# A change to a kernel

A Trainium2 kernel in Tile for eight cores. Each change is traced through the code before it is run; then its result is given, and at the end why.

## The reference

~~~python
import jax, jax.numpy as jnp
from jax import lax
import numpy as np
D_MODEL = 1024
BATCH = 1
SEQ = 2048
DEPTH = 1
N_META = 16
MIX_WIDTH = 2 * D_MODEL
DN_HEAD_DIM = 128
DN_WIDTH = D_MODEL
DN_HEADS = DN_WIDTH // DN_HEAD_DIM
DN_CONV = 4
CHUNK = 64
SC_WIDTH = MIX_WIDTH - DN_WIDTH
SC_CONV = 3
EPS = 1e-6
SPLITS = (
    3 * DN_WIDTH,
    4 * DN_WIDTH,
    4 * DN_WIDTH + DN_HEADS,
    4 * DN_WIDTH + 2 * DN_HEADS,
    4 * DN_WIDTH + 2 * DN_HEADS + SC_WIDTH,
    4 * DN_WIDTH + 2 * DN_HEADS + 2 * SC_WIDTH,
    4 * DN_WIDTH + 2 * DN_HEADS + 3 * SC_WIDTH,
)
IN_COLS = 4 * DN_WIDTH + 2 * DN_HEADS + 4 * SC_WIDTH
kernel_name = "hymba_gdn_shortconv_hybrid"
def rmsnorm(x, gain):
    xf = x.astype(jnp.float32)
    y = xf * lax.rsqrt(jnp.mean(xf * xf, axis=-1, keepdims=True) + EPS)
    return (y * gain.astype(jnp.float32)).astype(x.dtype)
def l2norm(x):
    return x * lax.rsqrt(jnp.sum(x * x, axis=-1, keepdims=True) + EPS)
def causal_dwconv(x, w):
    K = w.shape[0]
    L = x.shape[1]
    xp = jnp.pad(x, ((0, 0), (K - 1, 0), (0, 0)))
    y = xp[:, 0:L, :] * w[0]
    for j in range(1, K):
        y = y + xp[:, j:j + L, :] * w[j]
    return y
def chunk_gated_delta_rule(q, k, v, g, beta):
    Bsz, L, H, dk = q.shape
    dv = v.shape[-1]
    N = L // CHUNK
    def to_chunks(t):
        t = t.reshape((Bsz, N, CHUNK, H) + t.shape[3:])
        return jnp.moveaxis(t, 3, 1)
    q, k, v, g, beta = (to_chunks(t) for t in (q, k, v, g, beta))
    g = jnp.cumsum(g, axis=-1)
    idx = jnp.arange(CHUNK)
    causal = idx[:, None] >= idx[None, :]
    strict = idx[:, None] > idx[None, :]
    decay = jnp.exp(jnp.where(causal, g[..., :, None] - g[..., None, :], -jnp.inf))
    kk = jnp.einsum('bhnid,bhnjd->bhnij', k, k)
    a_low = jnp.where(strict, beta[..., :, None] * kk * decay, 0.0)
    tmat = a_low + jnp.eye(CHUNK, dtype=a_low.dtype)
    u = lax.linalg.triangular_solve(tmat, v * beta[..., None], left_side=True, lower=True, unit_diagonal=True)
    w = lax.linalg.triangular_solve(tmat, k * (beta * jnp.exp(g))[..., None], left_side=True, lower=True, unit_diagonal=True)
    qk = jnp.einsum('bhnid,bhnjd->bhnij', q, k) * decay
    q_dec = q * jnp.exp(g)[..., None]
    g_last = g[..., -1]
    k_dec = k * jnp.exp(g_last[..., None] - g)[..., None]
    xs = tuple(jnp.moveaxis(t, 2, 0) for t in (u, w, qk, q_dec, k_dec, jnp.exp(g_last)))
    def step(S, inp):
        u_c, w_c, qk_c, qd_c, kd_c, gl_c = inp
        v_new = u_c - jnp.einsum('bhcd,bhde->bhce', w_c, S)
        o = jnp.einsum('bhcd,bhde->bhce', qd_c, S) + jnp.einsum('bhij,bhje->bhie', qk_c, v_new)
        S = S * gl_c[..., None, None] + jnp.einsum('bhcd,bhce->bhde', kd_c, v_new)
        return S, o
    S0 = jnp.zeros((Bsz, H, dk, dv), jnp.float32)
    _, o = lax.scan(step, S0, xs)
    o = jnp.moveaxis(o, 0, 2)
    return jnp.moveaxis(o, 1, 3).reshape(Bsz, L, H, dv)
def hybrid_layer(x, norm_g, w_in, dn_conv_w, dn_A_log, dn_dt_bias, dn_out_g, sc_conv_w, w_out):
    Bsz, L, _ = x.shape
    f32 = jnp.float32
    h = rmsnorm(x, norm_g)
    p = h @ w_in
    qkv, dn_z, dn_a, dn_b, sc_b, sc_c, sc_h, sc_z = jnp.split(p, SPLITS, axis=-1)
    qkv = jax.nn.silu(causal_dwconv(qkv, dn_conv_w)).astype(f32)
    q, k, v = jnp.split(qkv, 3, axis=-1)
    q = l2norm(q.reshape(Bsz, L, DN_HEADS, DN_HEAD_DIM)) * (DN_HEAD_DIM ** -0.5)
    k = l2norm(k.reshape(Bsz, L, DN_HEADS, DN_HEAD_DIM))
    v = v.reshape(Bsz, L, DN_HEADS, DN_HEAD_DIM)
    g = -jnp.exp(dn_A_log.astype(f32)) * jax.nn.softplus(dn_a.astype(f32) + dn_dt_bias.astype(f32))
    beta = jax.nn.sigmoid(dn_b.astype(f32))
    pad_front = (-N_META) % CHUNK
    pad_back = (-(pad_front + L)) % CHUNK
    def padt(t):
        return jnp.pad(t, ((0, 0), (pad_front, pad_back)) + ((0, 0),) * (t.ndim - 2))
    o = chunk_gated_delta_rule(padt(q), padt(k), padt(v), padt(g), padt(beta))[:, pad_front:pad_front + L]
    o = rmsnorm(o, dn_out_g) * jax.nn.silu(dn_z.astype(f32).reshape(Bsz, L, DN_HEADS, DN_HEAD_DIM))
    o_dn = o.reshape(Bsz, L, DN_WIDTH).astype(x.dtype)
    y = sc_b * causal_dwconv(sc_c * sc_h, sc_conv_w)
    o_sc = (y * jax.nn.silu(sc_z)).astype(x.dtype)
    mix = jnp.concatenate([o_dn, o_sc], axis=-1)
    return x + mix @ w_out
def setup_float32(seed: int = 0) -> dict:
    key = jax.random.key(0)
    ks = jax.random.split(key, 12)
    x = jax.random.normal(ks[0], (BATCH, SEQ, D_MODEL), jnp.float32)
    meta_tokens = jax.random.normal(ks[1], (N_META, D_MODEL), jnp.float32)
    norm_g = 1.0 + 0.02 * jax.random.normal(ks[2], (DEPTH, D_MODEL), jnp.float32)
    w_in = jax.random.normal(ks[3], (DEPTH, D_MODEL, IN_COLS), jnp.float32) * (D_MODEL ** -0.5)
    dn_conv_w = jax.random.normal(ks[4], (DEPTH, DN_CONV, 3 * DN_WIDTH), jnp.float32) * (DN_CONV ** -0.5)
    dn_A_log = jnp.log(jax.random.uniform(ks[5], (DEPTH, DN_HEADS), jnp.float32, 1.0, 16.0))
    dt = jnp.exp(jax.random.uniform(ks[6], (DEPTH, DN_HEADS), jnp.float32, np.log(1e-3), np.log(1e-1)))
    dn_dt_bias = dt + jnp.log(-jnp.expm1(-dt))
    dn_out_g = 1.0 + 0.02 * jax.random.normal(ks[7], (DEPTH, DN_HEAD_DIM), jnp.float32)
    sc_conv_w = jax.random.normal(ks[8], (DEPTH, SC_CONV, SC_WIDTH), jnp.float32) * (SC_CONV ** -0.5)
    w_out = jax.random.normal(ks[9], (DEPTH, MIX_WIDTH, D_MODEL), jnp.float32) * (MIX_WIDTH ** -0.5)
    final_g = 1.0 + 0.02 * jax.random.normal(ks[10], (D_MODEL,), jnp.float32)
    return {"x": x, "meta_tokens": meta_tokens, "norm_g": norm_g, "w_in": w_in,
            "dn_conv_w": dn_conv_w, "dn_A_log": dn_A_log, "dn_dt_bias": dn_dt_bias,
            "dn_out_g": dn_out_g, "sc_conv_w": sc_conv_w, "w_out": w_out, "final_g": final_g}
def reference_float32(x, meta_tokens, norm_g, w_in, dn_conv_w, dn_A_log, dn_dt_bias, dn_out_g, sc_conv_w, w_out, final_g):
    Bsz = x.shape[0]
    meta = jnp.broadcast_to(meta_tokens[None].astype(x.dtype), (Bsz, N_META, D_MODEL))
    h = jnp.concatenate([meta, x], axis=1)
    for l in range(DEPTH):
        h = hybrid_layer(h, norm_g[l], w_in[l], dn_conv_w[l], dn_A_log[l], dn_dt_bias[l],
                         dn_out_g[l], sc_conv_w[l], w_out[l])
    return rmsnorm(h[:, N_META:], final_g)
_drawn_inputs = setup_float32
def setup_float32(seed=0):
    import zlib
    import numpy as np
    out = dict(_drawn_inputs(seed))
    spreads = {}
    factors = {'meta_tokens': 3.271, 'norm_g': 2.956, 'dn_out_g': 7.781, 'final_g': 2.921}
    for name, (base, spread) in spreads.items():
        noise = np.random.default_rng([zlib.crc32(name.encode()), seed]).standard_normal(out[name].shape)
        drawn = base * np.exp(spread * noise) if base else spread * noise
        out[name] = __import__('jax').numpy.asarray(drawn.astype(out[name].dtype))
    for name, factor in factors.items():
        out[name] = (out[name] * factor).astype(out[name].dtype)
    return out
def setup_inputs():
    return {k: jnp.asarray(v).astype(jnp.bfloat16) for k, v in setup_float32(0).items()}
def reference(**inputs):
    out = reference_float32(**{k: v.astype(jnp.float32) for k, v in inputs.items()})
    return jax.tree.map(lambda v: v.astype(jnp.bfloat16), out)
~~~

## The kernel

This version passes the check below. Parts that the changes do not touch are left out, as marked.

~~~python
import numpy as np
import ml_dtypes
import concourse.bass as bass
from concourse import mybir
from concourse.libnrt import PhysicalAddress, physical_to_logical_core_id
from concourse.replica_groups import get_dma_mask_from_physical
BF = mybir.dt.bfloat16
F32 = mybir.dt.float32
ALU = mybir.AluOpType
ACTF = mybir.ActivationFunctionType
GROUP = [list(range(8))]
D = 1024
NM = 16
NT = 17
POS = NT * 128
EPS = 1e-6
# ... lines 17 to 20 left out
def _consts():
    i = np.arange(128)
    ident = np.eye(128, dtype=np.float32)
    cum = (i[:, None] <= i[None, :]).astype(np.float32)
    strict = np.where(i[None, :] > i[:, None], 0.0, NEG).astype(np.float32)
    incl = np.where(i[None, :] >= i[:, None], 0.0, NEG).astype(np.float32)
    m1t = ((i[None, :] == i[:, None] + 1) & (i[:, None] % 2 == 0)).astype(np.float32)
    lev = []
    for b in LEVELS[:-1]:
        kb, ib = i[:, None] // b, i[None, :] // b
        lev.append(((kb + 1 == ib) & (kb % 2 == 0)).astype(np.float32))
    bf = np.concatenate([ident, strict, incl, m1t] + lev, axis=1)
    return bf.astype(ml_dtypes.bfloat16), cum
# ... lines 34 to 40 stand in the diff
        self.chains.append([prio, 0.0, None, gen])
    def run(self):
        while self.chains:
            ok = []
            for c in self.chains:
                if c[2] is not None and c[2] in self.ev:
                    c[1] = max(c[1], self.ev[c[2]])
                    c[2] = None
                if c[2] is None:
                    ok.append(c)
# ... lines 51 to 61 left out
            if r[0] == "wait":
# ... lines 63 to 83 left out
def kernel(tc, ins, outs):
    nc = tc.nc
    out = outs[0]
    V, S, P, T = nc.vector, nc.scalar, nc.gpsimd, nc.tensor
    x, w_in, w_out = ins["x"], ins["w_in"], ins["w_out"]
    pid = nc.partition_id()
# ... lines 90 to 99 left out
    ):
        xo = big.tile([128, 2, D], BF, name="xo")
        nc.sync.dma_start(out=xo[:, 0, :], in_=x[0, bass.ds(pid * 128, 128), :])
        C = big.tile([128, cbf.shape[1]], BF, name="C")
# ... lines 104 to 107 left out
        ident = C[:, 0:128]
# ... lines 109 to 115 left out
        wqkv = big.tile([128, 3, 8, 128], BF, name="wqkv", tag="wqkv")
# ... lines 117 to 133 left out
        ones1 = big.tile([128, 1], BF, name="ones1")
        V.memset(ones1[:], 1.0)
        mhalf = big.tile([128, 4], F32, name="mhalf")
        V.memset(mhalf[:], -0.5)
        eb = big.tile([128, 1], F32, name="eb")
        V.memset(eb[:], EPS)
        hm = big.tile([128, 8, 128], BF, name="hm", tag="hm")
# ... lines 141 to 144 left out
        def rsq(a):
            p, n = a.shape
            P.tensor_scalar(a, a, EPS, None, ALU.add)
            P.tensor_tensor(a, a, mhalf[0:p, 0:n], ALU.pow)
        def stats(src, n):
            ss = work.tile([128, 1], F32, name="ss", bufs=3)
            xs = work.tile([128, D], BF, name="xs", tag="xs", bufs=3)
# ... lines 152 to 154 left out
        def scaled(src, n, st):
            xs, ss = st
# ... lines 157 to 162 left out
        def bank(shape, name):
            tag = BT[bank_n[0] % 6]
            bank_n[0] += 1
            return ps.tile(shape, F32, name=name, tag=tag, bufs=2)
        def transp(xs, n, k0, k1):
            pt = bank([128, 4, 128], "pt")
# ... lines 169 to 178 left out
        pp = ps.tile([128, 24], F32, name="pp", tag="s", bufs=1)
# ... lines 180 to 185 left out
        sp = big.tile([128, 2, NT], F32, name="sp")
        def exchange(dst, src):
            with tc.collective(replica_groups=GROUP, shared_outs=[dst], sems=1) as cc:
                cc.remote_dma_broadcast_einops(dst, src, remote_sem=cc.sems[0], rearrange="R p S c -> S p R c")
                cc.wait_inc(cc.sems[0], 16, acquire=[dst])
        bc = []
        xss = {0: xs0}
        with tc.collective(replica_groups=GROUP, shared_outs=[hx[0][:], hx[1][:]], sems=len(PIECES)) as cc:
            for n, (i, k0, k1) in enumerate(PIECES):
                if i not in xss:
                    xss[i] = scaled(xo[:, i, :], 128, st1)
                pt = transp(xss[i], 128, k0, k1)
                V.tensor_tensor(hmine[i][:, k0:k1, :], pt[:, 0:k1 - k0, :],
                                gT[:, k0:k1].unsqueeze(2).to_broadcast([128, k1 - k0, 128]), ALU.mult)
                cc.remote_dma_broadcast_einops(
                    hx[i][:, :, k0:k1, :].rearrange("p r k t -> p r (k t)"),
                    hmine[i][:, k0:k1, :].rearrange("p k t -> p (k t)"),
                    remote_sem=cc.sems[n], repeat="R p c -> S p R c")
                bc.append(cc.last_trigger)
# ... lines 205 to 210 stand in the diff
        for k in range(8):
            T.matmul(pt[:, k, :], lhsT=xs[:NM, k * 128:(k + 1) * 128], rhs=ident[0:NM, 0:NM], start=True, stop=True)
        V.tensor_tensor(hm[:, :, 112:128], pt[:], gT[:].unsqueeze(2).to_broadcast([128, 8, NM]), ALU.mult)
        pab = ps.tile([128, 3, 16], F32, name="pab", tag="o", bufs=1)
        for i in range(3):
            for k in range(8):
                T.matmul(pab[:, i, :], lhsT=hmine[i][:, k, :] if i < 2 else hm[:, k, :], rhs=wab[:, k, :], start=(k == 0), stop=(k == 7))
        V.tensor_copy(abm[:].rearrange("p s i h -> p i h s"), pab[:].rearrange("p i (h s) -> p i h s", h=2))
        exchange(abr[:].rearrange("p r i h -> p r (i h)"), abm[:].rearrange("p s i h -> p s (i h)"))
        def params():
            pp = ps.tile([128, 24], F32, name="pp2", tag="s", bufs=1)
# ... lines 222 to 228 stand in the diff
        def late(o, i_, n=2):
            after(nc.sync.dma_start(out=o, in_=i_), bc[n])
        cum = big.tile([128, 128], F32, name="cum")
        late(cum[:], cf32_d[:, :])
        wz = big.tile([128, 8, 128], BF, name="wz")
        late(wz[:], wv[:, :, bass.ds(pid * 128 + 3072, 128)], 4)
        wsc = big.tile([128, 4, 8, 128], BF, name="wsc")
        for s in (1, 2, 0, 3):
            late(wsc[:, s], wv[:, :, bass.ds(pid * 128 + 4112 + s * 1024, 128)], 4)
        late(C[:, 512:], cbf_d[:, 512:], 4)
        wo = big.tile([128, 16, D], BF, name="wo")
# ... lines 240 to 242 left out
        fg = big.tile([128, D], BF, name="fg")
        late(fg[:], ins["final_g"][:].unsqueeze(0).to_broadcast([128, D]), 4)
        qk = big.tile([128, 2, POS], BF, name="qk")
        vT = big.tile([128, POS], BF, name="vT")
        P.memset(qk[:, :, 0:112], 0.0)
        P.memset(vT[:, 0:112], 0.0)
        pre = [big.tile([128, 3 + NM + 2048], BF, name=f"pre{s}", tag=f"pre{s}") for s in range(3)]
        for s in range(3):
            P.memset(pre[s][:, 0:3], 0.0)
        G = big.tile([128, 2, NT], F32, name="G")
        g = big.tile([128, NT], F32, name="g")
        def gates_g():
            for h, sc, bi in ((0, 1.0, hdf[:, 1:2]), (1, -1.0, 0.0)):
                S.activation(sp[:, h, 0:1], abr[:, 0, 2, h:h + 1], ACTF.Softplus, scale=sc, bias=bi)
                S.activation(sp[:, h, 1:17].rearrange("p (i r) -> p r i", i=2), abr[:, :, 0:2, h], ACTF.Softplus, scale=sc, bias=bi)
            V.tensor_scalar(g[:], sp[:, 0, :], na[:], None, ALU.mult)
        def gates_cum():
            pg = ps.tile([128, 2, NT], F32, name="pg", tag="s", bufs=1)
# ... lines 261 to 267 stand in the diff
            return hx[w // 2][:, 4 * (w % 2):4 * (w % 2) + 4, k, :]
        def gproj(w, wi, dst_ps):
            for k in range(8):
                rhs = hm[:, k, 112:128] if wi == 0 else rhs_of(wi, k)
                T.matmul(dst_ps, lhsT=w[:, k, :], rhs=rhs, start=(k == 0), stop=(k == 7))
                if wi:
                    yield (0.263, ())
            if wi == 0:
                yield (0.2, ())
        def drain(gen):
            for _ in gen:
# ... lines 279 to 295 stand in the diff
                if wi:
# ... lines 297 to 308 stand in the diff
                if not one:
                    lag.remove(one)
        def squares(wi):
            t0, n = span(wi)
            lo, hi = (0, 128) if wi == 0 else (112 + t0, 112 + t0 + n)
# ... lines 314 to 324 stand in the diff
            drain(gproj(wz, wi, pz[:]))
            S.activation(zs[:, 512 * (wi - 1):512 * wi], pz[:], ACTF.Silu)
        pend = []
        pms = {}
        for n, (i, k0, k1) in enumerate(PIECES[:3]):
            if n == 2:
                params()
                pm0 = ps.tile([128, 3, 16], F32, name="pm0", tag="s", bufs=1)
                for s in (2, 1, 0):
                    drain(gproj(wqkv[:, s], 0, pm0[:, s, :]))
            for wi in (1, 2):
                for s in (2, 1, 0):
                    if k0 == 0:
                        pms[wi, s] = bank([128, 512], "pm")
                    for k in range(k0, k1):
                        T.matmul(pms[wi, s][:], lhsT=wqkv[:, s, k, :], rhs=rhs_of(wi, k), start=(k == 0), stop=(k == 7))
        gates_g()
        for s in (2, 1, 0):
            conv(0, s, pm0[:, s, :])
# ... lines 344 to 413 stand in the diff
                pb = fbank("pb")
# ... lines 415 to 482 stand in the diff
            V.tensor_scalar(e[:, 0, :], e[:, 0, :], -0.5 * float(np.log(128.0)), None, ALU.add)
# ... lines 484 to 490 stand in the diff
            S.activation(s2[:], e[:, 1, :], ACTF.Exp)
            V.tensor_scalar(s2[:], s2[:], -1.0, None, ALU.mult)
# ... lines 493 to 509 stand in the diff
                self.gi, self.cs, self.n = gi, cs, len(cs)
                self.np = 0
            def t(self, name):
                return name if self.n > 1 else name + "_0"
            @property
            def b(self):
# ... lines 516 to 522 left out
            def ps(self, shape, name):
                if self.n > 1:
                    return ps.tile(shape, F32, name=name, tag="dA" if self.gi % 2 else "dB", bufs=2)
                self.np += 1
                return ps.tile(shape, F32, name=name, tag="so"[self.np % 2], bufs=1)
        def chain(G_):
# ... lines 529 to 564 stand in the diff
                pk = dp([128, 2, 256], "pk")
                for m in range(h, h + m2):
                    c = cs[m]
                    T.matmul(pk[:, m - h, :], lhsT=qk[:, 1, c * 128:(c + 1) * 128], rhs=qk[:, :, c * 128:(c + 1) * 128],
                             start=True, stop=True)
                V.scalar_tensor_tensor(nT[:, h:h + m2, :], pk[:, 0:m2, 128:256], -1.0, D1[:, h:h + m2, :], ALU.mult, ALU.mult)
                V.tensor_tensor(kq[:, h:h + m2, 1, :], pk[:, 0:m2, 0:128], D2[:, h:h + m2, :], ALU.mult)
                yield (0.26, [("D", 0.35), ("D", 0.35)] if h or n == 1 else (), [] if h or n == 1 else [("D", 0.7)])
            nTb = {}
            def mask(b, eng):
                nTb[b] = work.tile([128, n, 128], BF, name="nTb", tag=G_.t("nTb"), bufs=6 if n > 1 else 3)
                eng.tensor_tensor(nTb[b][:], nT[:], levm[b].unsqueeze(1).to_broadcast([128, n, 128]), ALU.mult)
            XX = work.tile([128, 2, n, 128], BF, name="XX", tag=G_.t("XX"), bufs=G_.b)
            V.tensor_tensor(XX[:, 1, 0:n, :], nT[:, 0:n, :], m1t.unsqueeze(1).to_broadcast([128, n, 128]), ALU.mult)
            V.tensor_tensor(XX[:, 1, 0:n, :], XX[:, 1, 0:n, :], ident.unsqueeze(1).to_broadcast([128, n, 128]), ALU.add)
            yield ("bg", f"init{G_.gi}", [("D", 0.34 * f), ("D", 0.34 * f)])
            mask(2, V)
            yield ("bg", f"m{G_.gi}_2", [("D", 0.34 * f)])
            mask(4, V)
            yield ("bg", f"m{G_.gi}_4", [("D", 0.34 * f)])
            mask(8, P)
            yield ("bg", f"m{G_.gi}_8", [("P", 1.1 * f)])
            vn = work.tile([128, n, 2, 128], BF, name="vn", tag=G_.t("vn"), bufs=G_.b)
            for h in range(0, n, 2):
                m2 = min(2, n - h)
                pt = dp([128, 2, 256], "ptk")
                for m in range(h, h + m2):
# ... lines 592 to 599 stand in the diff
            yield ("wait", f"init{G_.gi}")
            px = dp([128, 4, 128], "px")
            for m in range(n):
                T.matmul(px[:, m, :], lhsT=XX[:, 1, m, :], rhs=ident, start=True, stop=True)
            S.copy(XX[:, 0, 0:n, :], px[:, 0:n, :])
            yield (0.26 * f, [("A", 0.48 * f)])
            vX0 = XX[:]
            for b in LEVELS:
                if n == 1 and b >= NM:
                    break
                nb = 64 // b
                Y = yfull[b, G_.gi % 2]
# ... lines 612 to 618 left out
                else:
                    yield ("wait", f"m{G_.gi}_{b}")
# ... lines 621 to 627 left out
                pz = dp([128, 2, 4, 64], "pz2")
# ... lines 629 to 638 left out
                src = pz[:, :, 0:n, :].rearrange("p s c (m b) -> p s (c m) b", b=b)
# ... lines 640 to 651 left out
            for h in range(0, n, 2):
                m2 = min(2, n - h)
                pa = dp([128, 2, 256], "pa")
                for m in range(h, h + m2):
                    T.matmul(pa[:, m - h, :], lhsT=uw[:, m, 1, :], rhs=kq[:, m, :, :], start=True, stop=True)
                S.copy(at[:, h:h + m2, :], pa[:, 0:m2, 0:128])
                V.tensor_tensor(qe[:, h:h + m2, :], pa[:, 0:m2, 128:256],
                                qd[:, h * 128:(h + m2) * 128].rearrange("p (c d) -> p c d", d=128), ALU.add)
                yield (0.26, [("A", 0.34)], [("D", 0.34)])
            G_.kq, G_.uw, G_.at, G_.qe = kq, uw, at, qe
            yield ("sig", f"uw{G_.gi}")
        Sbs = {}
# ... lines 664 to 670 stand in the diff
                        T.matmul(pS, lhsT=G_.kq[:, m, 0, :], rhs=G_.uw[:, m, 0, :], start=True, stop=(c == 0))
# ... lines 672 to 684 stand in the diff
                m = m0 + j
                T.matmul(po[:, j, :], lhsT=G_.kq[:, m, 1, :], rhs=G_.uw[:, m, 0, :], start=True, stop=False)
                T.matmul(po[:, j, :], lhsT=G_.qe[:, m, :], rhs=Sbs[c0 + j][:], start=False, stop=True)
            so = work.tile([128, 2], F32, name="so", bufs=4)
            og = work.tile([128, 2, 128], BF, name="og", bufs=3)
            for j in range(w):
                S.activation(og[:, j, :], po[:, j, :], ACTF.Square, scale=float(128 ** -0.5), accum_out=so[:, j:j + 1])
            yield (0.13 * w, [("A", 0.25 * w)])
            rsq(so[:, 0:w])
            yield (0, [("P", 0.8)])
            for j in range(w):
                S.activation(og[:, j, :], po[:, j, :], ACTF.Copy, scale=so[:, j:j + 1])
            yield (0, [("A", 0.25 * w)])
# ... lines 698 to 709 stand in the diff
                yield from one
        g0 = Grp(0, [0])
        gs = [Grp(1 + i, list(range(1 + 4 * i, 5 + 4 * i))) for i in range(4)]
        def chain2(a, b):
# ... lines 714 to 729 stand in the diff
~~~

## The check

Each version is built for the chip and then run in the instruction-level simulator with its race detector on. The run must end, and the outputs must be finite and agree with the reference within bounds. A version can fail by a data race, a semaphore race, a deadlock, NaN or inf, wrong values, a read of memory that it has not written, or a refusal by the build. The simulator fills memory that was never written with NaN and refuses most reads of bytes that still belong to an earlier tile. Tile gives a tile its slot at its first write; tiles of one tag take their slots in the order in which the code first writes them, while other ready work may be reordered; a deadlock over slots is found when the kernel is built.

## Change 1, to the kernel above

~~~diff
--- before.py
+++ after.py
@@ -34,7 +34,7 @@
 class Sched:
     def __init__(self):
         self.t = 0.0
-        self.eng = {"A": 0.0, "D": 0.0, "P": 0.0, "X": 0.0}
+        self.eng = {"A": 3.0, "D": 4.0, "P": 0.0, "X": 0.0}
         self.ev = {}
         self.chains = []
     def add(self, prio, gen):
@@ -205,6 +205,8 @@
             for n, (i, k0, k1) in enumerate(PIECES):
                 cc.wait_inc(cc.sems[n], 16, acquire=[hx[i][:, :, k0:k1, :]])
         prT = big.tile([128, 24], F32, name="prT")
+        doh = big.tile([128, 1], F32, name="doh")
+        prh = big.tile([128, 12], F32, name="prh")
         dog = prT[:, 23:24]
         xs = scaled(xm[:], NM, stm)
         pt = ps.tile([128, 8, NM], F32, name="ptm", tag="s", bufs=1)
@@ -222,7 +224,9 @@
             T.matmul(pp[:], lhsT=pr[:], rhs=ident[0:24, 0:24], start=True, stop=True)
             V.tensor_copy(prT[:, 8:20], pp[:, 8:20])
             V.tensor_scalar(prT[:, 20:23], pp[:, 20:23], 0.5, None, ALU.mult)
+            V.tensor_scalar(prh[:], pp[:, 8:20], 0.5, None, ALU.mult)
             V.tensor_copy(prT[:, 23:24], pp[:, 23:24])
+            V.tensor_scalar(doh[:], pp[:, 23:24], 0.5, None, ALU.mult)
             V.tensor_copy(hdf[:], hd[:])
             S.activation(na[:], hdf[:, 0:1], ACTF.Exp)
             V.tensor_scalar(na[:], na[:], -1.0, None, ALU.mult)
@@ -261,7 +265,6 @@
             T.matmul(pg[:, 0, :], lhsT=cum[:], rhs=g[:], start=True, stop=True)
             T.matmul(pg[:, 1, :], lhsT=onesf[:], rhs=g[:], start=True, stop=True)
             V.tensor_copy(G[:], pg[:])
-        pss = ps.tile([128, 2, NT], F32, name="pss", tag="o", bufs=1)
         zs = big.tile([128, 2048], BF, name="zs")
         def rhs_of(wi, k):
             w = wi - 1
@@ -279,17 +282,21 @@
                 pass
         def span(wi):
             return (0, NM) if wi == 0 else (NM + 512 * (wi - 1), 512)
-        taps = lambda s: [prT[:, 8 + 3 * j + s:9 + 3 * j + s] for j in range(4)]
+        def taps(s, wi):
+            src, o = (prT, 8) if wi < 3 else (prh, 0)
+            return [src[:, o + 3 * j + s:o + 1 + 3 * j + s] for j in range(4)]
         lag = []
         def conv(wi, s, pm):
             t0, n = span(wi)
+            step_conv()
             S.copy(pre[s][:, 3 + t0:3 + t0 + n], pm[:, 0:n])
-            cv = work.tile([128, 512], BF, name="cv", tag="cv", bufs=5)
-            tp = taps(s)
+            cv = work.tile([128, 512], BF, name="cv", tag="cv", bufs=6)
+            tp = taps(s, wi)
             S.activation(cv[:, 0:n], pm[:, 0:n], ACTF.Copy, scale=tp[3])
             if wi:
-                c0 = work.tile([128, 512], BF, name="c0", tag="cv", bufs=5)
+                c0 = work.tile([128, 512], BF, name="c0", tag="cv", bufs=6)
                 P.tensor_tensor(c0[:, 0:n], pre[s][:, t0:t0 + n], tp[0].to_broadcast([128, n]), ALU.mult)
+            dst = (qk[:, s, :] if s < 2 else vT[:])[:, 112 + t0:112 + t0 + n]
             def tap(j):
                 V.scalar_tensor_tensor(cv[:, 0:n], pre[s][:, t0 + j:t0 + j + n], tp[j], cv[:, 0:n], ALU.mult, ALU.add)
             def fin():
@@ -297,12 +304,21 @@
                     V.tensor_tensor(cv[:, 0:n], cv[:, 0:n], c0[:, 0:n], ALU.add)
                 else:
                     tap(0)
-                dst = (qk[:, s, :] if s < 2 else vT[:])[:, 112 + t0:112 + t0 + n]
                 S.activation(dst, cv[:, 0:n], ACTF.Silu)
                 if s == 0:
                     pend.append(squares(wi))
-            lag.append([lambda: tap(2), lambda: tap(1), fin])
-            step_conv()
+            def fin_add():
+                P.tensor_tensor(cv[:, 0:n], cv[:, 0:n], c0[:, 0:n], ALU.add)
+            def fin_silu():
+                silu_half(dst, cv[:])
+                if s == 0:
+                    pend.append(squares(wi))
+            lag.append([lambda: tap(2), lambda: tap(1)] + ([fin] if wi < 3 else [fin_add, fin_silu]))
+            lag[-1].pop(0)()
+        def silu_half(dst, src, scale=1.0):
+            th = work.tile([128, 512], F32, name="th", bufs=1)
+            S.activation(th[:], src, ACTF.Tanh, scale=scale)
+            V.scalar_tensor_tensor(dst, th[:], 1.0, src, ALU.add, ALU.mult)
         def step_conv():
             for one in list(lag):
                 one.pop(0)()
@@ -314,11 +330,11 @@
             sqk = work.tile([128, 2, 512], BF, name="sqk", tag="xs", bufs=3)
             V.tensor_tensor(sqk[:, :, 0:hi - lo], qk[:, :, lo:hi], qk[:, :, lo:hi], ALU.mult)
             return sqk, lo, hi
-        def ssq(args):
+        def ssq(args, pss, c_off):
             sqk, lo, hi = args
             for c in range(lo // 128, hi // 128):
                 for s in range(2):
-                    T.matmul(pss[:, s, c:c + 1], lhsT=sqk[:, s, c * 128 - lo:(c + 1) * 128 - lo], rhs=ones1[:],
+                    T.matmul(pss[:, s, c - c_off:c - c_off + 1], lhsT=sqk[:, s, c * 128 - lo:(c + 1) * 128 - lo], rhs=ones1[:],
                              start=True, stop=True)
         def z_window(wi):
             pz = bank([128, 512], "pz")
@@ -344,70 +360,77 @@
         for wi in (1, 2):
             for s in (2, 1, 0):
                 conv(wi, s, pms[wi, s])
-        for wi in (3, 4):
-            for s in (2, 1, 0):
-                pm = bank([128, 512], "pm")
-                drain(gproj(wqkv[:, s], wi, pm[:]))
-                conv(wi, s, pm)
-            if wi == 4:
+        for wi in (1, 2):
+            step_conv()
+            z_window(wi)
+        step_conv()
+        gates_cum()
+        def qkv_chain():
+            for wi in (3, 4):
+                for s in (2, 1, 0):
+                    pm = fbank("pm")
+                    yield from gproj(wqkv[:, s], wi, pm[:])
+                    conv(wi, s, pm)
+                    yield (0, (), [("A", 1.6), ("D", 2.0), ("P", 2.2)])
+            for wi in (3, 4):
+                pz = fbank("pz")
+                yield from gproj(wz, wi, pz[:])
+                silu_half(zs[:, 512 * (wi - 1):512 * wi], pz[:], 0.5)
                 step_conv()
-                step_conv()
-            z_window(2 * wi - 5)
-            if wi == 3:
-                for _ in range(2):
-                    ssq(pend.pop(0))
-                gates_cum()
-            else:
-                ssq(pend.pop(0))
-                ssq(pend.pop(0))
-            z_window(2 * wi - 4)
+                if wi == 4:
+                    step_conv()
+                    step_conv()
+                yield (0, (), [("A", 1.1), ("D", 2.0)])
+            assert not lag and len(pend) == 2
+            yield ("bg", "sqB", [("D", 0.7)])
         mixc = [big.tile([128, 8, 128], BF, name=f"mixc{i}", tag=f"mixc{i}") for i in range(2)]
-        mixall = big.tile([128, 3, 8, 128], BF, name="mixall", tag="wqkv")
-        mixd = [mixall[:, 0], mixall[:, 1]]
+        mixd = []
         mixcr = [big.tile([128, 8, 128], BF, name=f"mixcr{i}", tag=f"hmine{i}") for i in range(2)]
-        mixdr = [big.tile([128, 8, 128], BF, name="mixdr0", tag="hm")[:], mixall[:, 2]]
+        mixdr = []
+        blk = []
         fin = [nc.dram_tensor(f"fin{i}", [8, 128, D], BF) for i in range(2)]
-        blk = tc.collective(replica_groups=GROUP, sems=6, shared_outs=[
-            mixcr[0][:], mixcr[1][:], mixdr[0], mixdr[1], fin[0][:, :, :], fin[1][:, :, :]])
-        cx = blk.__enter__()
-        def exch(k, dst, src):
-            inc = cx.remote_dma_broadcast_einops(dst, src, remote_sem=cx.sems[k], rearrange="R p S c -> S p R c")
-            cx.wait_inc(cx.sems[k], inc, acquire=[dst])
+        def exch(n, dst, src):
+            inc = blk[1].remote_dma_broadcast_einops(dst[:], src[:], remote_sem=blk[1].sems[n], rearrange="R p S c -> S p R c")
+            blk[1].wait_inc(blk[1].sems[n], inc, acquire=[dst[:]])
         def gather(i, of):
-            total = 0
             for arm in tc.SwitchCoreId([mybir.EngineType.Pool], n=256):
                 chip = int(arm) % 128 // 8 * 8
                 me = arm.logical % 8
                 by_rank = {physical_to_logical_core_id(chip + k, arm.node_id_4) % 8: chip + k for k in range(8)}
                 to = PhysicalAddress.from_phys(by_rank[0], node_id=arm.node_id_4)
                 masks = [get_dma_mask_from_physical(by_rank[r], by_rank[0]) for r in range(8)]
-                cx.remote_dma(fin[i][me], of, remote_sem=cx.sems[4 + i], pid=to.pnc, routing_id=to.rid,
+                blk[1].remote_dma(fin[i][me], of, remote_sem=blk[1].sems[4 + i], pid=to.pnc, routing_id=to.rid,
                               dma_engine_mask=masks[me])
                 if me == 0:
-                    cx.wait_inc(cx.sems[4 + i], sum(bin(m).count("1") for m in masks), acquire=[fin[i][:, :, :]])
+                    blk[1].wait_inc(blk[1].sems[4 + i], sum(bin(m).count("1") for m in masks), acquire=[fin[i][:, :, :]])
             with tc.If(pid == 0):
-                nc.sync.dma_start(out=out[0, i * 1024:(i + 1) * 1024, :], in_=fin[i][:, :, :].rearrange("r p c -> (r p) c"))
-        hf = [big.tile([128, D], F32, name=f"hf{i}", tag=f"pre{i + 1}") for i in range(2)]
-        ch = big.tile([128, 2 + NM + 2048], BF, name="ch", tag="pre0")
+                nc.sync.dma_start(out=out[0, 1024 * i:1024 * (i + 1), :], in_=fin[i][:, :, :].rearrange("r p c -> (r p) c"))
         def fbank(name):
             return ps.tile([128, 512], F32, name=name, tag="mm", bufs=2)
         def mixc_at(wi):
             w = wi - 1
             return mixc[w // 2][:, 4 * (w % 2):4 * (w % 2) + 4, :].rearrange("p s t -> p (s t)")
         def sc_chain():
+            ch = big.tile([128, 2 + NM + 2048], BF, name="ch", tag="pre0")
+            mixd.extend(big.tile([128, 8, 128], BF, name=f"mixd{i}", tag=("hm", "pre2")[i]) for i in range(2))
             P.memset(ch[:, 0:2], 0.0)
-            for wi in range(5):
+            mixdr.extend(big.tile([128, 8, 128], BF, name=f"mixdr{i}", tag=("wqkv", "wz")[i]) for i in range(2))
+            blk.append(tc.collective(replica_groups=GROUP, sems=6, shared_outs=[
+                *(m[:] for m in mixcr + mixdr), *(f[:, :, :] for f in fin)]))
+            blk.append(blk[0].__enter__())
+            yield ("sig", "blk")
+            def chb(wi):
                 t0, n = span(wi)
                 pc = fbank("pc")
                 yield from gproj(wsc[:, 1], wi, pc[:, 0:n])
-                scc = work.tile([128, 512], BF, name="scc", tag="cv", bufs=5)
+                scc = work.tile([128, 512], BF, name="scc", tag="cv", bufs=6)
                 S.copy(scc[:, 0:n], pc[:, 0:n])
                 ph = fbank("ph")
                 yield from gproj(wsc[:, 2], wi, ph[:, 0:n])
                 V.tensor_tensor(ch[:, 2 + t0:2 + t0 + n], ph[:, 0:n], scc[:, 0:n], ALU.mult)
                 if wi == 0:
-                    continue
-                y = work.tile([128, 512], BF, name="y", tag="cv", bufs=5)
+                    return
+                y = work.tile([128, 512], BF, name="y", tag="cv", bufs=6)
                 V.tensor_scalar(y[:], ch[:, t0:t0 + n], prT[:, 20:21], None, ALU.mult)
                 for j in range(1, 3):
                     V.scalar_tensor_tensor(y[:], ch[:, t0 + j:t0 + j + n], prT[:, 20 + j:21 + j], y[:], ALU.mult, ALU.add)
@@ -415,68 +438,66 @@
                 yield from gproj(wsc[:, 0], wi, pb[:])
                 V.tensor_tensor(mixc_at(wi), pb[:], y[:], ALU.mult)
                 yield (0, (), [("D", 3.0), ("A", 0.5)])
-            yield ("sig", "schb")
-            for wi in range(1, 5):
-                pz = fbank("pzz")
-                yield from gproj(wsc[:, 3], wi, pz[:])
-                th = work.tile([128, 512], BF, name="th", bufs=1)
-                S.activation(th[:], pz[:], ACTF.Tanh, scale=0.5)
-                V.scalar_tensor_tensor(th[:], th[:], 1.0, pz[:], ALU.add, ALU.mult)
-                P.tensor_tensor(mixc_at(wi), mixc_at(wi), th[:], ALU.mult)
-                yield (0, (), [("D", 0.7), ("A", 0.5), ("P", 1.1)])
-                if wi in (2, 4):
-                    i = wi // 2 - 1
-                    exch(i, mixcr[i][:], mixc[i][:])
-                    if wi == 2:
-                        yield ("sig", "mixcr0")
-            for i in range(2):
-                for q in range(2):
-                    pw = yield from out_half(mixcr[i], 1, q)
-                    V.tensor_tensor(hf[i][:, q * 512:(q + 1) * 512], pw[:], xo[:, i, q * 512:(q + 1) * 512], ALU.add)
-                    yield (0, (), [("D", 0.6)])
-                yield ("sig", f"osc{i}")
-        def out_half(mr, s, q):
-            pw = fbank("pw")
-            for r in range(8):
-                T.matmul(pw[:], lhsT=mr[:, r, :], rhs=wo[:, s * 8 + r, q * 512:(q + 1) * 512],
-                         start=(r == 0), stop=(r == 7))
+            yield from chb(0)
+            for half in range(2):
+                for wi in (1 + 2 * half, 2 + 2 * half):
+                    yield from chb(wi)
+                for wi in (1 + 2 * half, 2 + 2 * half):
+                    pz = fbank("pzz")
+                    yield from gproj(wsc[:, 3], wi, pz[:])
+                    th = work.tile([128, 512], F32, name="th", bufs=1)
+                    S.activation(th[:], pz[:], ACTF.Tanh, scale=0.5)
+                    V.scalar_tensor_tensor(th[:], th[:], 1.0, pz[:], ALU.add, ALU.mult)
+                    P.tensor_tensor(mixc_at(wi), mixc_at(wi), th[:], ALU.mult)
+                    yield (0, (), [("D", 0.7), ("A", 0.5), ("P", 1.1)])
+                exch(half, mixcr[half], mixc[half])
+        def out_chain(i):
+            yield ("wait", f"mixd{i}")
+            hg = big.tile([128, D], F32, name=f"hg{i}", tag="pre1")
+            ss = work.tile([128, 2], F32, name="ss2", bufs=3)
+            of = work.tile([128, D], BF, name="of", tag="xs", bufs=3)
+            for q in range(2):
+                cols = slice(q * 512, (q + 1) * 512)
+                pw = fbank("pw")
+                T.matmul(pw[:], lhsT=ident, rhs=xo[:, i, cols], start=True, stop=False)
                 yield (0.263, ())
-            return pw
-        def out_chain():
-            for i in range(2):
-                yield ("wait", f"osc{i}")
-                yield ("wait", f"mixd{i}")
-                yield (0, [("X", 3.0)])
-                h = hf[i]
-                for q in range(2):
-                    pw = yield from out_half(mixdr[i], 0, q)
-                    V.tensor_tensor(h[:, q * 512:(q + 1) * 512], pw[:], h[:, q * 512:(q + 1) * 512], ALU.add)
-                    yield (0, (), [("D", 0.6)])
-                ss = work.tile([128, 1], F32, name="ss", bufs=3)
-                of = work.tile([128, D], BF, name="of", tag="xs", bufs=3)
-                S.activation(of[:], h[:], ACTF.Square, scale=1.0 / 32, accum_out=ss[:])
-                yield (0, [("D", 0.6), ("A", 1.1)])
-                rsq(ss[:])
-                yield (0, [("P", 0.8)])
-                V.scalar_tensor_tensor(of[:], h[:], ss[:], fg[:], ALU.mult, ALU.mult)
-                gather(i, of[:])
-                yield (0, (), [("D", 1.2)])
+                for r in range(16):
+                    mr = mixcr[i] if r < 8 else mixdr[i]
+                    T.matmul(pw[:], lhsT=mr[:, r % 8, :], rhs=wo[:, (r + 8) % 16, cols], start=False, stop=(r == 15))
+                    yield (0.263, ())
+                S.activation(of[:, cols], pw[:], ACTF.Square, scale=1.0 / 32, accum_out=ss[:, q:q + 1])
+                V.tensor_tensor(hg[:, cols], pw[:], fg[:, cols], ALU.mult)
+                yield (0, (), [("A", 0.57), ("D", 0.6)])
+            a = ss[:, 0:1]
+            P.tensor_scalar(a, a, ss[:, 1:2], EPS, ALU.add, ALU.add)
+            P.tensor_tensor(a, a, mhalf[:, 0:1], ALU.pow)
+            V.tensor_scalar(of[:, 0:512], hg[:, 0:512], a, None, ALU.mult)
+            S.activation(of[:, 512:], hg[:, 512:], ACTF.Copy, scale=a)
+            gather(i, of[:])
         gd = {}
-        def gates_chain():
-            def sm(name, shape=(128, NT)):
-                gd[name] = big.tile(list(shape), F32, name=name)
-                return gd[name]
-            lnr = sm("lnr", (128, 2, NT))
-            yield (0, [("X", 2.5)])
+        def gates_chain(h):
+            c0, c1 = (0, 9) if h == 0 else (9, NT)
+            n = c1 - c0
+            gd[h] = {}
+            def sm(name, shape=None, dt=F32):
+                gd[h][name] = big.tile(shape or [128, n], dt, name=f"{name}{h}")
+                return gd[h][name]
+            lnr = sm("lnr", [128, 2, n])
+            if h == 0:
+                yield (0, [("X", 2.5)])
+                pss = ps.tile([128, 2, n], F32, name="pssA", tag="o", bufs=1)
+            else:
+                yield ("wait", "sqB")
+                pss = fbank("pssB")[:, 0:2 * n].rearrange("p (s c) -> p s c", s=2)
             while pend:
-                ssq(pend.pop(0))
-            S.activation(lnr[:], pss[:], ACTF.Ln, bias=eb[:])
-            Gc, Gt = G[:, 0, :], G[:, 1, :]
-            e = sm("e", (128, 2, NT))
-            ehl = gd["ehl"] = big.tile([128, 2, 2, NT], BF, name="ehl")
+                ssq(pend.pop(0), pss, c0)
+            S.activation(lnr[:], pss[:, :, :], ACTF.Ln, bias=eb[:])
+            Gc, Gt, spb = G[:, 0, c0:c1], G[:, 1, c0:c1], sp[:, 1, c0:c1]
+            e = sm("e", [128, 2, n])
+            ehl = sm("ehl", [128, 2, 2, n], BF)
             b1 = sm("b1")
             gb = sm("gb")
-            V.tensor_tensor(gb[:], Gc, sp[:, 1, :], ALU.subtract)
+            V.tensor_tensor(gb[:], Gc, spb, ALU.subtract)
             V.scalar_tensor_tensor(e[:, 1, :], lnr[:, 1, :], -0.5, gb[:], ALU.mult, ALU.add)
             V.scalar_tensor_tensor(b1[:], lnr[:, 1, :], -0.5, Gc, ALU.mult, ALU.subtract)
             V.scalar_tensor_tensor(e[:, 0, :], lnr[:, 0, :], -0.5, Gc, ALU.mult, ALU.add)
@@ -484,7 +505,12 @@
             V.tensor_copy(ehl[:, 0], e[:])
             V.tensor_tensor(ehl[:, 1], e[:], ehl[:, 0], ALU.subtract)
             yield (0.2, [("A", 1.6), ("D", 0.9)])
-            yield ("sig", "gates")
+            pt = ps.tile([4 * n, 128], F32, name="pet", tag="s", bufs=1)
+            T.matmul(pt[:], lhsT=ehl[:].rearrange("p t s c -> p (t s c)"), rhs=ident, start=True, stop=True)
+            eT = sm("eT", [4 * n, 128], BF)
+            V.tensor_copy(eT[:], pt[:])
+            yield (0.1, [("D", 0.3)])
+            yield ("sig", f"gates{h}")
             tmp = sm("tmp")
             V.tensor_tensor(tmp[:], Gt, b1[:], ALU.add)
             s2 = sm("s2")
@@ -493,17 +519,24 @@
             skd = sm("skd")
             S.activation(skd[:], tmp[:], ACTF.Exp)
             beta = sm("beta")
-            S.activation(beta[:], sp[:, 1, :], ACTF.Exp, scale=-1.0)
+            S.activation(beta[:], spb, ACTF.Exp, scale=-1.0)
             gl = sm("gl")
             S.activation(gl[:], Gt, ACTF.Exp)
             yield (0, (), [("A", 0.4)])
+        sel = []
+        for n in (9, 8):
+            sel.append(big.tile([4 * n, 2 * n], BF, name=f"sel{n}"))
+            V.tensor_tensor(sel[-1][:], ident[0:4 * n, 0:2 * n], ident[0:4 * n, 2 * n:4 * n], ALU.add)
         yfull = {}
         for b in LEVELS:
             for par in range(2):
                 yt = big.tile([128, 4, 128], BF, name=f"yf{b}_{par}")
                 P.memset(yt[:], 0.0)
                 yfull[b, par] = yt
-        Sf = big.tile([128, 128], F32, name="Sf")
+                if b == 64:
+                    yfull[b, 1] = yt
+                    break
+        Sf = big.tile([128, 128], F32, name="Sf", tag="cum")
         V.memset(Sf[:], 0.0)
         class Grp:
             def __init__(self, gi, cs):
@@ -529,36 +562,36 @@
             cs, n, dp = G_.cs, G_.n, G_.ps
             p0, p1, W = cs[0] * 128, (cs[-1] + 1) * 128, n * 128
             f = n / 4
-            yield ("wait", "gates")
-            ehl, b1, skd, s2, beta = gd["ehl"], gd["b1"], gd["skd"], gd["s2"], gd["beta"]
+            gh = int(G_.gi > 2)
+            yield ("wait", f"gates{gh}")
+            eT, b1, skd, s2, beta = (gd[gh][k] for k in ("eT", "b1", "skd", "s2", "beta"))
+            co, nh = (0, 9) if gh == 0 else (9, 8)
             pe1 = dp([128, 4, 128], "pe1")
             T.matmul(pe1[:, 0:n, :], lhsT=ident, rhs=strict.unsqueeze(1).to_broadcast([128, n, 128]), start=True, stop=False,
                      skip_group_check=True)
             for m, c in enumerate(cs):
-                for t in range(2):
-                    T.matmul(pe1[:, m, :], lhsT=ehl[:, t, 1, c:c + 1].to_broadcast([128, 128]), rhs=ident,
-                             start=False, stop=(t == 1), skip_group_check=True)
+                T.matmul(pe1[:, m, :], lhsT=sel[gh][:, nh + c - co:nh + c - co + 1].to_broadcast([4 * nh, 128]), rhs=eT[:],
+                         start=False, stop=True, skip_group_check=True)
             D1 = work.tile([128, n, 128], BF, name="D1", tag=G_.t("D1"), bufs=G_.b)
             for m, c in enumerate(cs):
-                S.activation(D1[:, m, :], pe1[:, m, :], ACTF.Exp, bias=b1[:, c:c + 1])
-            yield (0.8 * f, (), [("A", 1.0 * f)])
+                S.activation(D1[:, m, :], pe1[:, m, :], ACTF.Exp, bias=b1[:, c - co:c - co + 1])
+            yield (0.53 * f, (), [("A", 1.0 * f)])
             pe2 = dp([128, 4, 128], "pe2")
             for m, c in enumerate(cs):
-                for t in range(2):
-                    T.matmul(pe2[:, m, :], lhsT=ehl[:, t, 0, c:c + 1].to_broadcast([128, 128]), rhs=ident,
-                             start=(m == 0 and t == 0), stop=(t == 1), skip_group_check=True)
+                T.matmul(pe2[:, m, :], lhsT=sel[gh][:, c - co:c - co + 1].to_broadcast([4 * nh, 128]), rhs=eT[:],
+                         start=(m == 0), stop=True, skip_group_check=True)
             F = work.tile([128, W], BF, name="F", tag=G_.t("F"), bufs=G_.b3)
             S.activation(F[:, 0:W], pe2[:, 0:n, :].rearrange("p c t -> p (c t)"), ACTF.Exp)
             qd = F
             P.tensor_tensor(qd[:, 0:W], qk[:, 0, p0:p1], F[:, 0:W], ALU.mult)
-            yield (0.53 * f, [("A", 0.48 * f)], [("P", 1.1 * f)])
+            yield (0.26 * f, [("A", 0.48 * f)], [("P", 1.1 * f)])
             nT = work.tile([128, n, 128], BF, name="nT", tag=G_.t("nT"), bufs=G_.b)
             kq = work.tile([128, n, 2, 128], BF, name="kq", tag=G_.t("kq"), bufs=G_.b4)
             T.matmul(pe2[:, 0:n, :], lhsT=ident, rhs=incl.unsqueeze(1).to_broadcast([128, n, 128]), start=False, stop=True,
                      skip_group_check=True)
             D2 = work.tile([128, n, 128], BF, name="D2", tag=G_.t("D2"), bufs=G_.b)
             for m, c in enumerate(cs):
-                S.activation(D2[:, m, :], pe2[:, m, :], ACTF.Exp, bias=b1[:, c:c + 1])
+                S.activation(D2[:, m, :], pe2[:, m, :], ACTF.Exp, bias=b1[:, c - co:c - co + 1])
             yield (0.26 * f, [("A", 1.0 * f)])
             for h in range(0, n, 2):
                 m2 = min(2, n - h)
@@ -592,8 +625,8 @@
                     c = cs[m]
                     T.matmul(pt[:, m - h, 0:128], lhsT=qk[:, 1, c * 128:(c + 1) * 128], rhs=ident, start=True, stop=True)
                     T.matmul(pt[:, m - h, 128:256], lhsT=vT[:, c * 128:(c + 1) * 128], rhs=ident, start=True, stop=True)
-                    S.activation(vn[:, m, 0, :], pt[:, m - h, 128:256], ACTF.Copy, scale=beta[:, c:c + 1])
-                c = cs[h]
+                    S.activation(vn[:, m, 0, :], pt[:, m - h, 128:256], ACTF.Copy, scale=beta[:, c - co:c - co + 1])
+                c = cs[h] - co
                 V.tensor_tensor(vn[:, h:h + m2, 1, :], pt[:, 0:m2, 0:128], s2[:, c:c + m2].unsqueeze(2).to_broadcast([128, m2, 128]), ALU.mult)
                 V.tensor_tensor(kq[:, h:h + m2, 0, :], pt[:, 0:m2, 0:128], skd[:, c:c + m2].unsqueeze(2).to_broadcast([128, m2, 128]), ALU.mult)
                 yield (0.26, (), [("A", 0.5), ("D", 0.7)])
@@ -664,7 +697,7 @@
         def scan_chain(groups):
             for G_ in groups:
                 yield ("wait", f"uw{G_.gi}")
-                gl = gd["gl"]
+                gl, co = (gd[0]["gl"], 0) if G_.gi < 3 else (gd[1]["gl"], 9)
                 for m, c in enumerate(G_.cs):
                     if c < NT - 1:
                         pS = ps.tile([128, 128], F32, name="pS", tag="so"[c % 2] if c > 8 else "s", bufs=1)[:]
@@ -672,13 +705,15 @@
                         if c > 0:
                             T.matmul(pS, lhsT=G_.at[:, m, :], rhs=Sbs[c][:], start=False, stop=True)
                         Sb = work.tile([128, 128], BF, name="Sb", bufs=8)
-                        V.scalar_tensor_tensor(Sb[:], Sf[:], gl[:, c:c + 1], pS, ALU.mult, ALU.add)
-                        V.scalar_tensor_tensor(Sf[:], Sf[:], gl[:, c:c + 1], pS, ALU.mult, ALU.add)
+                        V.scalar_tensor_tensor(Sb[:], Sf[:], gl[:, c - co:c - co + 1], pS, ALU.mult, ALU.add)
+                        V.scalar_tensor_tensor(Sf[:], Sf[:], gl[:, c - co:c - co + 1], pS, ALU.mult, ALU.add)
                         Sbs[c + 1] = Sb
                         yield (0.13, [("D", 0.27)], [("D", 0.27)])
                     yield ("sig", f"S{c}")
+        left = [8, 8]
         def o_unit(G_, m0, w, tag, bufs):
             c0 = G_.cs[m0]
+            yield ("wait", "blk")
             yield ("wait", f"S{c0 + w - 2}")
             po = ps.tile([128, 4, 128], F32, name="po", tag=tag, bufs=bufs)
             for j in range(w):
@@ -698,12 +733,14 @@
             for j in range(w):
                 T.matmul(po[:, 2 + j, :], lhsT=og[:, j, :], rhs=ident, start=True, stop=True)
             i, s0 = (c0 - 1) // 8, (c0 - 1) % 8
-            V.scalar_tensor_tensor(mixd[i][:, s0:s0 + w, :], po[:, 2:2 + w, :], dog,
+            V.scalar_tensor_tensor(mixd[i][:, s0:s0 + w, :], po[:, 2:2 + w, :], dog if i == 0 else doh[:],
                                    zs[:, (c0 - 1) * 128:(c0 - 1 + w) * 128].rearrange("p (c t) -> p c t", t=128),
                                    ALU.mult, ALU.mult)
             yield (0.07 * w, [("D", 0.2 * w)])
-            if s0 + w == 8:
+            left[i] -= w
+            if left[i] == 0:
                 exch(2 + i, mixdr[i], mixd[i])
+                yield (0, [("X", 4.0)])
                 yield ("sig", f"mixd{i}")
         def seq(*chains):
             for one in chains:
@@ -714,16 +751,16 @@
             yield from chain(a)
             yield from chain(b)
         sched = Sched()
-        sched.add(0, gates_chain())
+        sched.add(0, gates_chain(0))
+        sched.add(0, gates_chain(1))
         sched.add(1, scan_chain([g0] + gs))
         sched.add(2, seq(*(o_unit(o, m0, 2, "o", 1) for o in gs[0:2] for m0 in (0, 2))))
-        for m0, w, gi, tag in ((0, 2, 2, "dA"), (2, 2, 2, "dA"), (0, 2, 3, "dB"), (2, 1, 3, "dB"), (3, 1, 3, "mm")):
+        for m0, w, gi, tag in ((0, 2, 2, "dA"), (2, 2, 2, "dA"), (0, 2, 3, "dB"), (2, 1, 3, "dB"), (3, 1, 3, "dA")):
             sched.add(2.1, o_unit(gs[gi], m0, w, tag, 2))
         sched.add(3, chain2(gs[0], gs[2]))
         sched.add(4, chain2(gs[1], gs[3]))
         sched.add(3.5, chain(g0))
-        sched.add(5, out_chain())
-        sched.add(6, sc_chain())
+        sched.add(6, seq(qkv_chain(), sc_chain(), out_chain(0), out_chain(1)))
         sched.run()
-        blk.__exit__(None, None, None)
+        blk[0].__exit__(None, None, None)
         ms.__exit__(None, None, None)
~~~

### Trace

1. Hunks in order.
 - `Sched.eng` start values change; these are planning numbers only.
 - `doh`, `prh` are added and written in `params`.
 - `pss` leaves tag "o"; `ssq` takes a target and an offset.
 - `taps` and `conv`: halved taps for windows 3 and 4, a three-stage lag, tag "cv" 5 to 6, new `silu_half` with `th`.
 - Windows 3 and 4 move into `qkv_chain` on `fbank` (tag "mm", 2 banks).
 - `mixd`, `mixdr`, `ch` and the collective open inside `sc_chain`, on tags hm, pre2, wqkv, wz, pre0.
 - `out_chain(i)` accumulates 17 matmuls in one bank; `hg` takes pre1.
 - `gates_chain(h)` splits columns 0..8 and 9..16; `eT` and `sel` replace the `ehl` broadcast.
 - `yfull[64, 1]` aliases `yfull[64, 0]`; `Sf` takes tag "cum".
 - `o_unit` waits for "blk" and counts `left`; one unit moves from "mm" to "dA".

2. Halved taps. `prh` holds 0.5 times `pp[:, 8:20]`, so `cv` is x/2. `(tanh(cv) + 1) * cv` equals silu(x). The highest index is 3*3+2 = 11, inside 12 columns. For z, `silu_half(zs, pz, 0.5)` gives 2*silu(z) in columns 1024..2047. Those belong to c0 >= 9, i = 1, where `doh` supplies 0.5. Windows 1 and 2 keep `Silu` and `dog`. The scales agree, and `params()` runs before any `conv`.

3. Slots of "cv". Conv k first runs `step_conv()`: k-1 does tap 1, k-2 does `fin_add`, k-3 does `fin_silu`. Then k writes `cv` and `c0`, and tap 2 follows. Tiles of k, k-1 and k-2 make 6, and k-3 has issued its last reader. With bufs=6 no tile waits on a later instruction of its own chain.

4. Lag and `pend`. After conv(2, 0), three `step_conv()` calls empty the lag and `pend` holds windows 0, 1, 2 in three "xs" slots. `gates_chain(0)` consumes them after 2.5 us of planned time. Window 3's squares come at the sixth conv, roughly six times 2.1 us of matmuls later. After the last conv three entries remain; four steps follow. `assert not lag and len(pend) == 2` therefore holds.

5. Square sums. Window 0 gives c = 0, window 1 gives 1..4, window 2 gives 5..8: nine columns. Window 3 starts at 112+16+1024 = 1152, so c = 9..12; window 4 gives 13..16, minus 9 is 0..7. Every column of `pssA` and `pssB` is written before `Ln`. Each matmul is its own start/stop group, so the bank-wide bit clear hurts none.

6. Selector. `ehl` flattens as t*2n + s*n + c. `sel` adds `ident[0:4n, 0:2n]` and `ident[0:4n, 2n:4n]`, so column j selects rows j and 2n+j, hi and lo. Row `eT[r, t]` is `ehl[t, r]`. For c = 5, half 0, s = 1: column 14, rows 14 and 32, right. For c = 16: nh = 8, column 8+7 = 15, rows 15 and 31. K is 36 or 32 rows from partition 0. The values in `eT` are already bf16, so the copy loses nothing.

7. Flags in `pe2`. Only m = 0 has `start`, clearing the bank's bits; m = 1..3 find clear bits and overwrite. This is the Trainium skill's rule under "PSUM — Partial Sum Buffer" for groups in one bank with disjoint columns. The later `incl` matmul then adds. In `pe1` the full-width `strict` matmul sets the bits first.

8. Offsets. gi 1, 2 cover c 1..8 and gi 3, 4 cover 9..16; `gh = int(G_.gi > 2)` and the scan's `G_.gi < 3` agree. `b1`, `beta`, `s2`, `skd`, `gl` all subtract `co`. The signal still precedes `skd` and `beta`. The dispatch lines of `run` are left out; the gates chains hold priority 0, ahead of the consumers.

9. Does `mixd[0]` on tag hm destroy `hm` before `chb(0)` reads it? "blk" is signalled before those matmuls. The slot passes only at the first write, and `hm`'s release depends on all its accessors. `chb(0)` needs only "mm" banks, `wsc` and `hm`, nothing from `mixd`, so the write waits without a cycle.

10. Other reuse. `wqkv` and `wz` are last read in `qkv_chain`, before `blk[0].__enter__()`. `pre0` and `pre2` have their last taps there as well. `hg` needs 4096 bytes; pre1 has 2067*2 = 4134. `Sf` follows `cum`, last read in `gates_cum`.

11. Can "Sb" (8 slots) deadlock now that `o_unit` waits for "blk"? The scan may reach c = 8 and ask for a ninth slot, which waits for `Sbs[1]`. Its reader, unit (1, 2), needs an "o" bank, `kq`, `uw`, `qe`. None depends on the ninth `Sb`. The second `pet` on "s" may queue behind `pS` of c = 8, but `qkv_chain` and "blk" do not need it. The planner can defer the stalled write, as a guess, so likely no cycle closes.

12. `out_chain`. The identity matmul puts `xo` in the bank; r = 0..7 pairs `mixcr` with `wo` 8..15, r = 8..15 pairs `mixdr` with `wo` 0..7. The two `Square` sums at scale 1/32 add to the mean; EPS and pow -0.5 run on SBUF on Pool, legal there. `hg` is scaled by `a` after both halves. `V` and `S` read `pw` in one bank, which Tile orders.

13. Exchanges. `left` falls 8 to 0 through widths 2,2,2,2 for half 0 and 2,2,2,1,1 for half 1. Each of sems 0..5 serves one transfer. All three late "dA" units are independent in their data, so the third likely only waits for a slot.

14. Does the alias `yfull[64, 1]` mix groups? Odd and even groups run in interleaved chains, so a yield between writing `Y` and reading it at b = 64 would let one overwrite the other in code order. Tile would order the accesses yet keep the wrong value. The lines that write and read `Y` are left out, so this remains open.

15. Space: one more `cv` and a wider `th` cost about 2 KiB; the `yfull` and `Sf` sharing returns about 1.5 KiB. The total cannot be formed.

16. Weighing. Scales, indices, slots and flags close on printed lines. The riskiest new access is the shared `Y` at level 64, which would give finite wrong values; no printed line shows the failing interleave. The tag-hm reuse is closed by the release over all accessors. The forecast is a pass, with wrong values as the main alternative.

Verdict before the run: it passes the check (chance of passing: 64 in 100).

### Result

The version passed the check.

## Why change 1 passed

A near version gave wrong values:

~~~text
AssertionError: relative error 1.789543e-01 > 2e-2
assert 0.17895431855128646 < 0.02
~~~

From that version to this one:

~~~diff
--- before.py
+++ after.py
@@ -206,4 +206,5 @@
                 cc.wait_inc(cc.sems[n], 16, acquire=[hx[i][:, :, k0:k1, :]])
         prT = big.tile([128, 24], F32, name="prT")
+        doh = big.tile([128, 1], F32, name="doh")
         prh = big.tile([128, 12], F32, name="prh")
         dog = prT[:, 23:24]
@@ -226,4 +227,5 @@
             V.tensor_scalar(prh[:], pp[:, 8:20], 0.5, None, ALU.mult)
             V.tensor_copy(prT[:, 23:24], pp[:, 23:24])
+            V.tensor_scalar(doh[:], pp[:, 23:24], 0.5, None, ALU.mult)
             V.tensor_copy(hdf[:], hd[:])
             S.activation(na[:], hdf[:, 0:1], ACTF.Exp)
@@ -732,5 +734,5 @@
                 T.matmul(po[:, 2 + j, :], lhsT=og[:, j, :], rhs=ident, start=True, stop=True)
             i, s0 = (c0 - 1) // 8, (c0 - 1) % 8
-            V.scalar_tensor_tensor(mixd[i][:, s0:s0 + w, :], po[:, 2:2 + w, :], dog,
+            V.scalar_tensor_tensor(mixd[i][:, s0:s0 + w, :], po[:, 2:2 + w, :], dog if i == 0 else doh[:],
                                    zs[:, (c0 - 1) * 128:(c0 - 1 + w) * 128].rearrange("p (c t) -> p c t", t=128),
                                    ALU.mult, ALU.mult)
~~~

The place that the near version broke is the z gate, which now carries two scales in one buffer. Windows 1 and 2 keep `S.activation(zs[...], pz[:], ACTF.Silu)` and give silu(z) in columns 0 to 1023. Windows 3 and 4 use `silu_half(zs[...], pz[:], 0.5)`. Its body forms (tanh(z/2) + 1) * z, which is 2 silu(z), in columns 1024 to 2047.

The output units read `zs` from `(c0 - 1) * 128`. Those with i = 1 start at c0 = 9, column 1024, so the boundary of i coincides with the change of scale. `dog if i == 0 else doh[:]`, with `doh` holding 0.5 times `pp[:, 23:24]`, cancels the factor there.

The near version multiplies by `dog` everywhere. Its second half of `mixd` is then twice too large. The factor enters after the per-head normalisation, so that cannot absorb it, and the final one rescales the whole row, residual and conv branch included. The result is finite and wrong: relative error 1.789543e-01 against 2e-2. The three differing places only create, fill and use `doh`, so the two runs together pin the cause. The deciding rule is the arithmetic of the code, not a chip rule.

The trace in hindsight. The forecast was right, and step 2 decided it: it derived 2*silu(z) in columns 1024..2047 and matched it to `doh`.

Step 1's "`pss` leaves tag "o"" is incomplete: `pssA`, for columns 0 to 8, is again a tile of tag "o", and only `pssB` moves to an `fbank` of tag "mm".

Step 9 is false in "needs only "mm" banks, `wsc` and `hm`": `chb(0)` also writes `ch` on tag "pre0" and `scc` on tag "cv".

Step 13 is loose in "Each of sems 0..5 serves one transfer": each serves one exchange or gather, but eight cores send in it; for sems 4 and 5 core 0 declares the summed bit counts of all eight masks, and its later read of `fin[i]` waits for that count.

Step 11's "The planner can defer the stalled write" was a guess, and a wrong one: the planner `Sched` goes by planned times and signals and knows no slots. Steps 4 and 8 leaned on left-out lines of `run`, and step 14 on left-out `Y` lines. The pass settles those doubts for this build and simulated run only.

To carry over. When a gate is rewritten so that part of a buffer holds twice the function, check that the compensating half is applied exactly to the columns written that way, and after any normalisation that could hide or lose it.
